# A change to a kernel

A Trainium2 kernel in raw Bass. Each change is traced through the code before it is run; then its result is given, and at the end why.

## The inputs

From the reference program:

~~~python
D_MODEL = 1024
BATCH = 1
SEQ = 256
DEPTH = 1
D_CONV = D_MODEL
CONV_WIDTH = 3
N_HEADS = 16
HEAD_DIM = 64
D_ATTN = N_HEADS * HEAD_DIM
ATTN_PATTERNS = ((128, 1), (512, 4), (2048, 16))
QB = 128
IN_COLS = 4 * D_CONV + 4 * D_ATTN + 2 * D_MODEL
EPS = 1e-6
DEPTH_2 = 2
N_MEM = 256
MAIN_W = 3 * D_MODEL // 4
N_HEADS_2 = MAIN_W // HEAD_DIM
MEM_HEADS = 4
MEM_W = D_MODEL - MAIN_W
MEM_HEAD_DIM = MEM_W // MEM_HEADS
MIX_W = MAIN_W + MEM_W
NSA_KV_HEADS = 1
NSA_KV_W = NSA_KV_HEADS * HEAD_DIM
CMP_LEN = 32
CMP_STRIDE = 16
CMP_HIDDEN = 4 * HEAD_DIM
SLC_BLOCK = 64
SLC_TOPK = 16
WINDOW = 512
NSA_Q_CHUNK = 64
FORCE_SCORE = 1.0e4
MOBA_BLOCK = 256
MOBA_TOPK = 3
MOBA_Q_CHUNK = 8
REL_BUCKETS = 32
REL_MAX_DIST = 128
D_FF = 2816
CONV_W = 3
N_A = DEPTH_2 // 2
N_B = DEPTH_2 - N_A
ALPHA = (2.0 * DEPTH_2) ** 0.25
BETA = (8.0 * DEPTH_2) ** -0.25
LN_EPS = 1e-5
NEG_INF = -1e30
TINY = 1e-30
A_IN = sum(A_IN_SIZES)
B_IN_SIZES = (MAIN_W, MEM_W)
B_IN = sum(B_IN_SIZES)
def setup_inputs(seed=0):
    out = dict(first_inputs(seed))
    for name, value in second_inputs(seed + 1).items():
        if name != "x":
            out[name + "_2"] = value
    return out
def setup_inputs(seed=0):
    import zlib
    import numpy as np
    out = dict(_drawn_inputs(seed))
    spreads = {}
    factors = {'norm_g': 3.77,
     'b_merge': 8.0,
     'final_g': 2.834,
     'a_cmp_pe_k_2': 8.0,
     'a_cmp_w1_k_2': 3.04,
     'a_cmp_w2_k_2': 3.168,
     'a_cmp_pe_v_2': 5.93,
     'a_w_mem_kv_2': 2.859,
     'b_w_mem_kv_2': 2.878,
     'ffn_conv_b_2': 8.0}
    for name, (base, spread) in spreads.items():
        noise = np.random.default_rng([zlib.crc32(name.encode()), seed]).standard_normal(out[name].shape)
        drawn = base * np.exp(spread * noise) if base else spread * noise
        out[name] = jnp.asarray(drawn.astype(out[name].dtype))
    for name, factor in factors.items():
        out[name] = (out[name] * factor).astype(out[name].dtype)
    return out
~~~

## The kernel

This version passes the check below. Parts that the changes do not touch are left out, as marked.

~~~python
from contextlib import ExitStack
import numpy as np
import concourse.bass as bass
from concourse import mybir
F32 = mybir.dt.float32
F32R = mybir.dt.float32r
BF16 = mybir.dt.bfloat16
ALU = mybir.AluOpType
ACT = mybir.ActivationFunctionType
AX = mybir.AxisListType
P = 128
T = 256
NT = T // P
D = 1024
# ... lines 15 to 17 left out
PAIRS2 = 6
NCMP = 15
# ... lines 20 to 27 left out
BIASW = 384
RELW = 512
CAUSAL = P + T
RING = 3
PER1 = 9
B_FIRST = KT
B_MIX = B_FIRST + PAIRS1 * PER1
B_KM0 = B_MIX + 3 * KT
B_NSA = B_KM0 + 2
# ... lines 37 to 47 left out
QUERY_BLOCK = (0, 1, 3, 5, 6, 7)
FILL_BLOCK = (2, 4, 8, 9)
PAIR_BANK = (5, 6, 4, 5, 6, 7, 6, 6, 6, 6)
FETCHED = {nm: (0, 1, 2, 3, 4, 5) if nm in ("n0", "n3") else (4, 5, 0, 1, 2, 3)
           for nm in ("n0", "n1", "n2", "n3", "n4")}
# ... lines 53 to 55 left out
WARM_PAIR = 6
WARM_SCORES = 4
def cmp_block(n):
    return B_CMP + n + n // 2
# ... lines 60 to 72 stand in the diff
    return before + 1
DEEP = 6
SLOT_SHIFT = 80
B_DEEP = B_KM0
def home_of(b):
    if b < B_DEEP:
        return b % RING
    m = (b - B_DEEP) % DEEP
    return RING + m if m < RING else (B_DEEP + m) % RING
def loads_of(b):
    if b < B_DEEP:
        return b // RING + 1
    earlier = len(range(home_of(b), B_DEEP, RING)) if home_of(b) < RING else 0
    return earlier + (b - B_DEEP) // DEEP + 1
def loads_per(b, blocks):
    return blocks // (RING if b < B_DEEP else DEEP)
class Chain:
    def __init__(self, engine, sem, per=0):
        self.engine, self.sem, self.per, self.n, self.i = engine, sem, per, 0, 0
    def begin(self, i):
        self.i, self.n = i, 0
    def link(self, instruction):
        self.n += 1
        instruction.then_inc(self.sem, 1)
        self.engine.wait_ge(self.sem, self.i * self.per + self.n if self.per else self.n)
    def end(self):
        assert self.n == self.per, self.n
def build_program(nc, a):
    ctx = ExitStack()
    with ctx:
        def sb(name, shape, dt=F32):
            return ctx.enter_context(nc.sbuf_tensor("sb_" + name, shape, dt))
# ... lines 105 to 107 left out
        bank = [two_banks[n // 2][:, n % 2 * 512:(n % 2 + 1) * 512] for n in range(4)]
# ... lines 109 to 111 left out
        raw = [sb(f"raw{n}", [P, KT, P]) for n in range(RING)]
        wh = [sb(f"wh{n}", [P, KT, P], F32R) for n in range(RING)]
        wl = [sb(f"wl{n}", [P, KT, P], F32R) for n in range(RING)]
        x_tok = sb("x_tok", [P, NT, D])
        z = sb("z", [P, NT, D])
# ... lines 117 to 123 stand in the diff
        flat = [sb(name, [P, 2 * KT * T + SLOT_SHIFT + 48], F32R) for name in ("mixh", "mixl")]
        mixh, mixl = [f[:, 0:2 * KT * T].rearrange("p (c k t) -> p c k t", c=2, k=KT) for f in flat]
        gates = sb("gates", [P, 2, KT, T])
# ... lines 127 to 134 left out
        bias = sb("bias", [P, 2, BIASW])
# ... lines 136 to 143 left out
        vm = sb("vm", [P, NT, T])
# ... lines 145 to 165 left out
        ident = sb("ident", [P, P])
        zeros = sb("zeros", [P, 512], BF16)
        relb = sb("relb", [33, 2 * PAIRS2])
# ... lines 169 to 174 stand in the diff
        relf = sc[0:2 * PAIRS2, 1, 0, :]
        hid_rows = sc[0:16, 1, 1, :]
        raw += [a4.rearrange("p a (b c) -> p (a b) c", c=P) for a4 in
                (gates[:, 0, 0:4, :], t_dg[:, :, :], gates[:, 0, 4:8, :])]
        for n in (2, 3, 0):
            place = slice(n * D + SLOT_SHIFT, (n + 1) * D + SLOT_SHIFT)
# ... lines 181 to 187 left out
        split_h, split_l, used = sem("split_h"), sem("split_l"), sem("used")
        gains_in, kv_free = sem("gains_in"), sem("kv_free")
        consts_in, ident_up, set_up = sem("consts_in"), sem("ident_up"), sem("set_up")
        dch, ach, pch = sem("dve_chain"), sem("act_chain"), sem("pool_chain")
# ... lines 192 to 197 left out
        S = {}
        norms = ["n0", "n1", "n2", "n3", "n4", "n5"]
        per_norm = {"sum": 2, "mean": 2, "var": 2, "rstd": 2, "z": 4, "x": 2, "half": 2, "off": 2,
                    "turned": KT, "xf": 6, "xf_act": 2, "xh": KT, "xl": KT}
        first_norm = {"sum": 1, "mean": 2, "x": 1, "half": 1, "off": 2}
# ... lines 203 to 209 left out
        def turned_x(nm, k):
            bk = bank[{"n0": (0, 1, 2, 3), "n3": (0, 1, 2, 4)}.get(nm, (4, 5, 6, 7))[k // 2]]
            return bk[:, (k % 2) * T:(k % 2 + 1) * T]
        def norm_wait(engine, nm, what, count):
            before = norms.index(nm) - first_norm.get(what, 0)
            engine.wait_ge(S[nm, what], before * per_norm[what] + count)
# ... lines 216 to 230 left out
            S["p3", what] = sem(f"p3_{what}")
# ... lines 232 to 235 left out
        def _(sp):
# ... lines 237 to 251 left out
            with sp.Fori(1, B_DEEP // RING) as i:
                for n in range(RING):
                    sp.wait_ge(split_l, i * RING + (n - RING + 1))
                    load(i * RING + n, n)
            for b in range(B_DEEP // RING * RING, B_DEEP):
                sp.wait_ge(split_l, b - RING + 1)
# ... lines 258 to 277 left out
            for n in range(2):
                cols = slice(n * 512, (n + 1) * 512)
                norm_wait(sp, "n5", "z", 3 + n)
                sp.dma_start(a["out"][0, P:2 * P, cols], x_tok[:, 1, cols]).then_inc(out_done, 16)
            sp.wait_ge(out_done, 16 * 3)
        @block.gpsimd
        def _(pool):
            chain = Chain(pool, pch)
            pool.memset(half[:, :], -0.5).then_inc(set_up, 1)
            chain.link(pool.memset(ident[:, :], 0.0))
            pool.affine_select(out=ident[:, :], in_=ident[:, :], compare_op=ALU.not_equal, fill=1.0,
# ... lines 289 to 291 left out
            pool.wait_ge(set_up, 6)
            def rstd(nm, t, eps):
                norm_wait(pool, nm, "var", t + 1)
                var, share = st[:, 6 + t:7 + t], 1.0 / D
# ... lines 296 to 303 stand in the diff
                    pool.dma_start(gb[:, 1, :], shift.partition_broadcast(P)).then_inc(gb_in, 16)
            def alibi(i):
                if not isinstance(i, int) or i:
                    pool.wait_ge(S["p1", "max"], i * 4)
                pool.dma_start(bias[:, :, 0:T], a["alibi"][bass.ds(i, 1)].rearrange(
                    "a p (h c) -> p (a h) c", h=2)).then_inc(S["p1", "bias_in"], 16)
            for t in range(NT):
                rstd("n0", t, EPS_RMS)
# ... lines 312 to 326 left out
            def relative(ph, i, per):
                if i > 0:
                    pool.wait_ge(S[ph, "max"], i * per)
                pool.dma_start(bias[:, :, :], skewed_rows(i)).then_inc(S[ph, "bias_in"], 16)
# ... lines 331 to 336 left out
            for i in range(PAIRS2):
# ... lines 338 to 348 left out
                for h in range(2):
                    for t in range(NT):
                        c = 8 + 2 * h + t
                        p = prc[i % 2][:, t, h, 0:NCMP]
                        pool.tensor_scalar(p, p, rg[:, c:c + 1], None, ALU.mult).then_inc(S["p3", "prob_pool"], 1)
# ... lines 354 to 369 left out
        def _(act):
            chain = Chain(act, ach)
            def make_high(b, more=0, slot=None):
                act.wait_ge(landed[home_of(b)], (loads_of(b) + more) * 16)
                act.activation(wh[slot_of(b) if slot is None else slot][:, :, :], raw[home_of(b)][:, :, :], ACT.Copy).then_inc(split_h, 1)
            def refill(i, b, per=RING):
                if isinstance(i, int):
                    i, b = 0, b + per * i
                    if b + RING >= N_BLOCKS:
                        return
                    act.wait_ge(used, used_before(b + RING))
                    make_high(b + RING)
                    return
                act.wait_ge(used, i * per + (b + 1))
                make_high(b + RING, i * loads_per(b + RING, per), slot_of(b + RING + per))
            def norm_var(nm, centred, soon=None):
                for t in range(1 if nm == "n4" else NT):
                    norm_wait(act, nm, "mean" if centred else "sum", t + 1)
                    if t:
                        norm_wait(act, nm, "var", t)
                    act.activation(sq[:, :], z[:, t, :], ACT.Square,
                                   bias=st[:, 4 + t:5 + t] if centred else 0.0,
                                   accum_out=st[:, 6 + t:7 + t]).then_inc(S[nm, "var"], 1)
                    if t == 0 and soon is not None:
                        refill(0, soon)
            def norm_high(nm, g, b):
                shift = [0.0 if b is None else gbt[:, b, k:k + 1] for k in range(KT)]
                for k in range(KT):
# ... lines 398 to 400 left out
                    act.activation(xh[:, k, :], turned_x(nm, k), ACT.Identity, scale=gbt[:, g, k:k + 1],
                                   bias=shift[k]).then_inc(S[nm, "xh"], 1)
                for k in (6, 7):
                    act.activation(xf[:, k, :], turned_x(nm, k), ACT.Identity, scale=gbt[:, g, k:k + 1],
                                   bias=shift[k]).then_inc(S[nm, "xf_act"], 1)
            def exps(ph, branch, h, causal=True, to=pr):
                for t in range(NT):
                    c = branch * 4 + h * 2 + t
                    cols = s384(t) if causal else slice(t * T, (t + 1) * T)
# ... lines 410 to 412 left out
            for t in range(NT):
                act.wait_ge(x_in[t], 16)
                act.activation(z[:, t, :], x_tok[:, t, :], ACT.Square,
                               accum_out=st[:, 6 + t:7 + t]).then_inc(S["n0", "var"], 1)
            act.wait_ge(gains_in, 16)
            def raw_high(k):
# ... lines 419 to 422 left out
                act.activation(xh[:, k, :], xf[:, k, :], ACT.Copy).then_inc(S["n0", "xh"], 1)
# ... lines 424 to 437 left out
            act.activation(t_d[:, :], bank[0][:, 0:T], ACT.Copy).then_inc(spread_s, 1)
            act.wait_ge(consts_in, 16 * 7)
            act.activation(bmh[:, :, :], bm[:, :, :], ACT.Copy, scale=0.5).then_inc(ach, 1)
            chain.n += 1
            act.wait_ge(ach, chain.n)
            def scaled_high(k):
                act.wait_ge(used, k + 1)
                act.wait_ge(p1_xm, k + 1)
                act.activation(xh[:, k, :], xf[:, k, :], ACT.Copy).then_inc(p1_xh, 1)
# ... lines 447 to 450 left out
            norm_wait(act, "n0", "rstd", 2)
# ... lines 452 to 454 left out
            def first(i):
                def made(p):
                    act.wait_ge(used, i * PER1 + (B_FIRST + p + 1))
# ... lines 458 to 464 left out
                act.activation(k_s[:, :], bank[1][:, 0:T], ACT.Copy).then_inc(S["p1", "free_act"], 1)
                again(1)
                made(2)
                act.activation(t_a[:, :], bank[2][:, 0:T], ACT.Copy).then_inc(S["p1", "free_act"], 1)
# ... lines 469 to 480 left out
                act.activation(t_c[:, :], bank[2][:, 0:T], ACT.Tanh, scale=0.5).then_inc(S["p1", "tz"], 1)
                again(5)
                made(6)
                act.activation(t_d[:, :], bank[0][:, 0:T], ACT.Tanh, scale=0.5).then_inc(S["p1", "ta"], 1)
# ... lines 485 to 489 left out
                act.activation(gates[:, 0, bass.ds(i, 1), :], bank[1][:, 0:T].unsqueeze(1), ACT.Tanh,
                               scale=0.5, bias=bmh[:, 0, bass.ds(i, 1)]).then_inc(S["p1", "free_act"], 1)
# ... lines 492 to 496 left out
                act.activation(gates[:, 1, bass.ds(i, 1), :], bank[2][:, 0:T].unsqueeze(1), ACT.Tanh,
                               scale=0.5, bias=bmh[:, 1, bass.ds(i, 1)]).then_inc(S["p1", "free_act"], 1)
# ... lines 499 to 502 left out
            def merge(i, buf=0):
                act.wait_ge(S["p2", "m"], i + 1)
                act.activation(mh[:, buf, :], t_c[:, :], ACT.Copy, scale=0.5).then_inc(S["p2", "mh"], 1)
            for j in range(KT // 2):
# ... lines 507 to 515 left out
                if j:
                    act.wait_ge(used, b + 5)
# ... lines 518 to 524 left out
                if j < 2:
                    part = slice(j * KT // 2, (j + 1) * KT // 2)
                    act.activation(memh[:, part, :], memf[:, part, :], ACT.Copy).then_inc(mem_h, 1)
# ... lines 528 to 530 left out
            def memory_keys(b):
                act.wait_ge(used, b + 2)
                for n in range(2):
                    act.activation(km[:, n, :], bank[2 + n][:, 0:T], ACT.Copy).then_inc(kv_free, 1)
# ... lines 535 to 539 left out
            def pt_evac(ph, want, dst, src):
                act.wait_ge(S[ph, "turned"], want)
                act.activation(dst, src, ACT.Copy).then_inc(S[ph, "pt_act"], 1)
# ... lines 543 to 568 left out
            act.wait_ge(used, b + 2)
            act.activation(ks2[0:DH, CMP:], bank[1][0:DH, 0:T], ACT.Copy).then_inc(S["p3", "free_act"], 1)
            act.activation(ks2[DH:P, CMP:], bank[1][0:DH, 0:T], ACT.Copy).then_inc(S["p3", "free_act"], 1)
            act.activation(kw2[0:DH, :], bank[1][DH:P, 0:T], ACT.Copy).then_inc(S["p3", "free_act"], 1)
            act.activation(kw2[DH:P, :], bank[1][DH:P, 0:T], ACT.Copy).then_inc(S["p3", "free_act"], 1)
            refill(0, b + 1)
            act.wait_ge(S["p3", "blk"], 1)
            act.activation(blkh[:, :, :, :], blk[:, :, :, :], ACT.Copy).then_inc(S["p3", "blkh"], 1)
            refill(0, b + 2)
            refill(0, b + 3)
            act.wait_ge(S["p3", "gate_in"], 1)
            act.activation(t_c[:, 72:144], t_c[:, 0:72], ACT.Tanh, scale=0.5).then_inc(S["p3", "free_act"], 1)
            def queries(i):
                n = QUERY_BLOCK[i]
# ... lines 583 to 592 stand in the diff
                    refill(0, pair_at(n))
# ... lines 594 to 600 stand in the diff
            for h in range(2):
                act.activation(vc[32 * h:32 * h + 16, :], bank[3][0:16, 192:256], ACT.Copy
                               ).then_inc(S["p3", "cmp"], 1)
            def branch_exps(i, br, heads=(0, 1)):
                for h in heads:
                    act.wait_ge(S["p3", "max"], i * 12 + (br * 4 + 2 * h + 2))
                    exps("p3", br, h, to=prs[i % 2])
            def compressed_exps(i):
# ... lines 609 to 611 left out
                for h in range(2):
                    for t in range(NT):
                        c = 8 + 2 * h + t
                        act.activation(prc[i % 2][:, t, h, 0:NCMP], scc[:, h, t, 0:NCMP], ACT.Exp,
                                       bias=mx[:, c:c + 1], scale=-1.0, accum_out=den[:, c:c + 1]
# ... lines 617 to 622 left out
            def nsa(i):
# ... lines 624 to 638 left out
                    memory_exps("pm3", 0)
                if i + 4 < PAIRS2:
                    queries(i + 4)
# ... lines 642 to 647 stand in the diff
            norm_var("n2", True, B_KM)
            refill(0, B_KM + 1)
            norm_high("n2", 2, 3)
            memory_keys(B_KM)
            def ffn(ph, layer, b0):
                def base(i, c):
                    act.activation(t_a[:, :], bank[2 * c][:, 0:T], ACT.Identity,
                                   bias=convf[:, layer, bass.ds(i, 1), 3], scale=convf[:, layer, bass.ds(i, 1), 2]
# ... lines 656 to 659 left out
                def high(i, c):
                    act.wait_ge(S[ph, "m"], i + 1)
                    act.activation(mh[:, c, :], t_c[:, :], ACT.Copy).then_inc(S[ph, "mh"], 1)
                def products(j):
# ... lines 664 to 668 left out
                    act.wait_ge(used, j * 6 + (b + 1))
# ... lines 670 to 675 left out
                    act.wait_ge(used, j * 6 + (b + 3))
# ... lines 677 to 683 left out
                    if not first:
                        act.wait_ge(used, j * 6 + (b + 5))
# ... lines 686 to 699 left out
            act.wait_ge(used, B_VM + 2)
# ... lines 701 to 703 left out
            act.wait_ge(used, B_QK)
            act.activation(v_both[:, 1, 0:512], bank[6][:, :], ACT.Copy).then_inc(v_up[1], 1)
            refill(0, B_QK - 1)
            def moba(i):
                b = B_QK + 2 * i
                act.wait_ge(used, b + 1)
                act.activation(q_s[:, :], bank[0][:, 0:T], ACT.Copy, scale=-0.125
                               ).then_inc(S["p5", "free_act"], 1)
                refill(0, b)
                act.wait_ge(used, b + 2)
                act.activation(k_s[:, :], bank[1][:, 0:T], ACT.Copy).then_inc(S["p5", "free_act"], 1)
# ... lines 715 to 725 left out
            for n in range(2):
                act.wait_ge(used, b + 1 + n)
                act.activation(qall[:, PAIRS2 + n, :], bank[n][:, 0:T], ACT.Copy, scale=-0.125
# ... lines 729 to 731 left out
            pt_evac("p5", 2 * PAIRS2 - 1, pt[:, 0, 0, 0:CAUSAL], bank[5][:, 0:CAUSAL])
            refill(0, b + 1)
            o_high("p5", PAIRS2 - 1, PAIRS2 - 1, 7)
# ... lines 735 to 740 stand in the diff
            for n in range(2):
                act.wait_ge(S["f1", "m"], FT - 1 + n)
                act.activation(two_banks[n][:, :], gb[:, n, :], ACT.Copy).then_inc(final_rows, 1)
            norm_var("n5", True)
        @block.vector
        def _(dve):
            chain = Chain(dve, dch)
            def make_low(b, more=0, slot=None):
                slot = slot_of(b) if slot is None else slot
# ... lines 750 to 752 left out
            def refill(i, b, per=RING):
                if isinstance(i, int):
                    i, b = 0, b + per * i
                    if b + RING >= N_BLOCKS:
                        return
                    make_low(b + RING)
                    return
                make_low(b + RING, i * per, slot_of(b + RING + per))
            def low(dst, src, high, s):
                dve.tensor_tensor(dst, src, high, ALU.subtract).then_inc(s, 1)
            def norm_x(nm, g, b, between={}):
                def fetch(k):
# ... lines 765 to 769 left out
                    if b is None:
                        dve.tensor_scalar(xf[:, k, :], ps, gbt[:, g, k:k + 1], None, ALU.mult
                                          ).then_inc(S[nm, "xf"], 1)
                    else:
                        dve.tensor_scalar(xf[:, k, :], ps, gbt[:, g, k:k + 1], gbt[:, b, k:k + 1],
                                          ALU.mult, ALU.add).then_inc(S[nm, "xf"], 1)
# ... lines 776 to 800 left out
            def norm_sum(nm, last_block, alpha, centred, x_from, fill=(), soon=None):
                fill = list(fill)
# ... lines 803 to 808 left out
                def mean(t, parts):
                    if parts == 1:
                        ins = dve.tensor_scalar(st[:, 4 + t:5 + t], st[:, t:t + 1], -1.0 / D, None, ALU.mult)
                    else:
                        ins = dve.tensor_scalar(st[:, 4 + t:5 + t], st[:, t:t + 1], st[:, 2:3], -1.0 / D,
                                                ALU.add, ALU.mult)
                    ins.then_inc(S[nm, "mean"], 1)
                def gained_last(t):
                    dve.wait_ge(final_rows, 1)
                    norm_wait(dve, nm, "mean", t + 1)
# ... lines 819 to 821 left out
                norm_wait(dve, nm, "half", 1)
                ins = add_up(0, slice(0, D), 0)
# ... lines 824 to 826 left out
                else:
                    ins.then_inc(S[nm, "sum"], 1)
                if nm == "n5":
                    gained_last(0)
                norm_wait(dve, nm, "half", 2)
                if nm == "n4":
                    for n in range(2):
                        cols = slice(n * D // 2, (n + 1) * D // 2)
                        if n:
                            dve.wait_ge(used, last_block + 1)
                        chain.link(dve.scalar_tensor_tensor(out=z[:, 1, cols], in0=x_tok[:, 1, cols], scalar=alpha,
                                                            in1=ysum[1][:, cols], op0=ALU.mult, op1=ALU.add))
                        chain.link(dve.bn_stats(pieces[:, 6 * n:6 * n + 6], z[:, 1, cols]))
                    norm_wait(dve, nm, "mean", 1)
                    dve.bn_aggr(moments[:, :], pieces[:, :]).then_inc(S[nm, "mean"], 1)
                    norm_wait(dve, nm, "mean", 2)
                    norm_wait(dve, nm, "var", 1)
                    dve.sem_inc(S[nm, "var"], 1)
                else:
                    chain.link(add_up(1, slice(0, D // 2), 2))
                    dve.wait_ge(used, last_block + 1)
                    ins = add_up(1, slice(D // 2, D), 1)
                if nm == "n4":
                    pass
                elif centred:
                    chain.link(ins)
                    mean(1, 2)
                else:
                    ins.then_inc(S[nm, "sum"], 1)
                if nm == "n5":
                    def shifted_last(t, cols):
                        norm_wait(dve, nm, "off", t + 1)
                        norm_wait(dve, nm, "rstd", t + 1)
                        dve.wait_ge(final_rows, 2)
                        return dve.scalar_tensor_tensor(out=x_tok[:, t, cols], in0=x_tok[:, t, cols],
                                                        scalar=st[:, 10 + t:11 + t], in1=two_banks[1][:, cols],
                                                        op0=ALU.mult, op1=ALU.add)
                    shifted_last(0, slice(0, D)).then_inc(S[nm, "z"], 2)
                    gained_last(1)
# ... lines 866 to 874 stand in the diff
                            dve.tensor_scalar(part, part, moments[:, 0:1], st[:, 10 + t:11 + t],
                                              ALU.subtract, ALU.mult).then_inc(S[nm, "z"], 1)
                        elif centred:
                            dve.tensor_scalar(part, part, st[:, 4 + t:5 + t], st[:, 10 + t:11 + t],
                                              ALU.add, ALU.mult).then_inc(S[nm, "z"], 1)
                        else:
                            dve.tensor_scalar(part, part, st[:, 10 + t:11 + t], None,
                                              ALU.mult).then_inc(S[nm, "z"], 1)
                    if t == 0 and soon is not None:
                        refill(0, soon)
                    if t == NT - 1:
                        for b in fill:
                            refill(0, b)
            def gained(nm, t):
                dve.wait_ge(gb_in, 16 + 32 * (norms.index(nm) - 1))
                return dve.tensor_tensor(x_tok[:, t, :], z[:, t, :], gb[:, 0, :], ALU.mult)
# ... lines 891 to 898 left out
            def score_min(ph, branch, h, src, guard, lead=0, turned=True):
                dve.sem_inc(seen, 1)
                for t in range(NT):
                    c = branch * 4 + h * 2 + t
                    keys = slice(P, T) if t == 0 else slice(0, T)
                    add = bias[:, h, keys]
                    if turned:
                        add = bias[:, h, BIASW - keys.stop:BIASW - keys.start][:, ::-1]
                    cols = slice(s384(t).start + lead * (t + 1), s384(t).stop + lead * (t + 1))
# ... lines 908 to 910 left out
            def scale_probs(ph, branch, h, factor, causal=True, p=pr):
                for t in range(NT):
                    c = branch * 4 + h * 2 + t
                    cols = s384(t) if causal else slice(t * T, (t + 1) * T)
                    dve.tensor_scalar(p[:, branch, h, cols], p[:, branch, h, cols],
                                      factor[:, c:c + 1], None, ALU.mult).then_inc(S[ph, "prob"], 1)
# ... lines 917 to 933 left out
            def scaled(k):
                norm_wait(dve, "n0", "xl", k + 1)
                dve.tensor_tensor(xf[:, k, :], xf[:, k, :], t_d[:, :], ALU.mult).then_inc(p1_xm, 1)
            def scaled_low(k):
                dve.wait_ge(used, k + 1)
# ... lines 939 to 950 left out
            for t in range(NT):
                norm_wait(dve, "n0", "rstd", t + 1)
# ... lines 953 to 970 left out
            norm_wait(dve, "n0", "rstd", 1)
            dve.tensor_scalar(v_all[:, 0, :], ysum[0][:, :], st[:, 10:11], None, ALU.mult).then_inc(v_up[0], 1)
# ... lines 973 to 976 left out
            def first(i):
                def made(p):
                    dve.wait_ge(used, i * PER1 + (B_FIRST + p + 1))
# ... lines 980 to 1014 left out
                dve.scalar_tensor_tensor(out=t_f[:, :], in0=t_c[:, :], scalar=1.0, in1=bank[2][:, 0:T],
                                         op0=ALU.add, op1=ALU.mult).then_inc(S["p1", "free_dve"], 1)
                dve.wait_ge(S["p1", "free_dve"], i * 4 + 8)
                dve.scalar_tensor_tensor(out=t_e[:, :], in0=t_f[:, :], scalar=0.5, in1=t_b[:, :],
                                         op0=ALU.mult, op1=ALU.mult).then_inc(S["p1", "yc"], 1)
# ... lines 1020 to 1022 left out
                dve.scalar_tensor_tensor(out=t_f[:, :], in0=t_d[:, :], scalar=1.0, in1=bank[0][:, 0:T],
                                         op0=ALU.add, op1=ALU.mult).then_inc(S["p1", "free_dve"], 1)
# ... lines 1025 to 1030 left out
                dve.scalar_tensor_tensor(out=t_g[:, :], in0=bank[7][:, 0:T], scalar=0.5, in1=t_f[:, :],
                                         op0=ALU.mult, op1=ALU.mult).then_inc(S["p1", "ya"], 1)
# ... lines 1033 to 1042 left out
            def part_c(i, b, c):
                dve.wait_ge(used, b)
# ... lines 1045 to 1049 left out
            def part_a(i, b, c):
                dve.wait_ge(used, b)
# ... lines 1052 to 1059 left out
            def part_low(i, c):
                dve.wait_ge(S["p2", "mh"], i + 1)
                dve.scalar_tensor_tensor(out=ml[:, c, :], in0=t_c[:, :], scalar=0.5, in1=mh[:, c, :].bitcast(F32),
                                         op0=ALU.mult, op1=ALU.subtract).then_inc(S["p2", "ml"], 1)
# ... lines 1064 to 1135 left out
            dve.wait_ge(used, b + 1)
            chain.link(dve.memset(blk[:, :, :, :], 0.0))
            for s in range(2):
                for par in range(2):
                    src = bank[0][s * DH:(s + 1) * DH, 0:T].rearrange("p (n l) -> p l n", l=16)
                    for lo in range(2):
                        dst = blk[par * DH:(par + 1) * DH, s, 8 * lo:8 * lo + 8, 0:NCMP]
                        taps = pe_kv[par * DH:(par + 1) * DH, s, 8 * lo:8 * lo + 8].unsqueeze(2)
                        ins = dve.tensor_tensor(dst, src[:, par:16:2, lo:lo + NCMP],
                                                taps.to_broadcast([DH, 8, NCMP]), ALU.add)
                        if (s, par, lo) != (1, 1, 1):
                            ins.then_inc(S["p3", "parts"], 1)
            ins.then_inc(S["p3", "blk"], 1)
# ... lines 1149 to 1152 left out
            dve.wait_ge(used, b + 4)
# ... lines 1154 to 1156 left out
            dve.tensor_copy(v_s[:, :, :], vg[:, :, 0:P]).then_inc(S["p3", "free_dve"], 1)
            refill(0, b + 3)
            dve.wait_ge(S["p3", "free_act"], 5)
            dve.tensor_scalar(g_nsa[:, :, :], t_c[:, 72:144].rearrange("p (t g) -> p t g", t=NT), 0.5, 0.5,
                              ALU.mult, ALU.add).then_inc(S["p3", "gate"], 1)
            def filler(i):
                n = FILL_BLOCK[i]
                bk = bank[PAIR_BANK[n]]
                dve.wait_ge(used, pair_at(n) + 1)
# ... lines 1166 to 1181 stand in the diff
                        first_key = (P if t == 0 else 0) + CMP_LEN - 1
                        last_at = BIASW - 1 - (first_key + CMP_STRIDE * (NCMP - 1))
                        dve.tensor_tensor_reduce(
                            scc[:, h, t, 0:NCMP], bank[h][:, (CMP + P) * t:(CMP + P) * t + NCMP],
                            bias[:, h, last_at:BIASW - first_key:CMP_STRIDE][:, ::-1],
                            1.0, NO_KEY, ALU.add, ALU.min, mx[:, c:c + 1]).then_inc(S["p3", "max"], 1)
            def branch_probs(i, n):
                gate = g_nsa[:, :, i * 6:i * 6 + 6].rearrange("p t (h r) -> p r h t", r=3)
                c = slice(4 * n, 4 * n + 4)
                dve.wait_ge(S["p3", "exp"], i * 12 + 4 * n + 4)
                chain.link(dve.tensor_scalar(deng[:, c], den[:, c], TINY, None, ALU.max))
                chain.link(dve.reciprocal(rden[:, c], deng[:, c]))
                if i and n:
                    dve.wait_ge(S["p3", "prob_pool"], 8 * (i - 1) + 4 * n)
                dve.tensor_tensor(rg[:, c].rearrange("p (h t) -> p h t", h=2),
                                  rden[:, c].rearrange("p (h t) -> p h t", h=2),
                                  gate[:, (1, 2, 0)[n]], ALU.mult).then_inc(S["p3", "rg"], 1)
# ... lines 1199 to 1202 left out
            def windowed(i):
                dve.wait_ge(S["p3", "rg"], 3 * i + 2)
                for h in range(2):
                    for t in range(NT):
                        c = 4 + 2 * h + t
                        p = prs[i % 2][:, 1, h, s384(t)]
                        dve.tensor_scalar(p, p, rg[:, c:c + 1], None, ALU.mult).then_inc(S["p3", "prob_last"], 1)
# ... lines 1210 to 1222 stand in the diff
            branch_probs(0, 0)
            for h in range(2):
                selected(0, h)
            for n in (1, 2):
                branch_probs(0, n)
            def nsa(i):
# ... lines 1229 to 1232 left out
                def compressed_out():
                    dve.wait_ge(S["p3", "turned"], i * 5 + 5)
                    for t in range(NT):
# ... lines 1236 to 1246 stand in the diff
                    selected(i + 1, 0)
                    if not early:
                        for h in range(2):
                            window_out(h)
                        branch_probs(i + 1, 1)
                        compressed_out()
# ... lines 1253 to 1260 stand in the diff
                else:
                    memory_softmax("pm3", 0)
                    for h in range(2):
# ... lines 1264 to 1274 stand in the diff
            norm_sum("n2", B_KM - 1, ALPHA, True, "n1", soon=B_KM)
            norm_x("n2", 2, 3)
            refill(0, B_KM + 1)
            def ffn(ph, layer, b0, nm):
                cf = Chain(dve, dchf[layer], 1)
                def taps(i, c):
                    cf.begin(i)
                    dve.wait_ge(S[ph, "base"], i + 1)
                    cf.link(dve.scalar_tensor_tensor(out=t_a[:, 1:T], in0=bank[2 * c][:, 0:T - 1],
                                                     scalar=convf[:, layer, bass.ds(i, 1), 1], in1=t_a[:, 1:T],
                                                     op0=ALU.mult, op1=ALU.add))
                    dve.scalar_tensor_tensor(out=t_a[:, 2:T], in0=bank[2 * c][:, 0:T - 2],
                                             scalar=convf[:, layer, bass.ds(i, 1), 0], in1=t_a[:, 2:T],
                                             op0=ALU.mult, op1=ALU.add).then_inc(S[ph, "free_a"], 1)
                    cf.end()
                def gated(i, b, c):
                    dve.wait_ge(used, b)
                    dve.wait_ge(S[ph, "g"], i + 1)
                    dve.tensor_tensor(t_c[:, :], bank[2 * c + 1][:, 0:T], t_b[:, :], ALU.mult
# ... lines 1294 to 1332 left out
            dve.wait_ge(used, B_QK)
# ... lines 1334 to 1370 left out
        def _(pe):
            def stationary(slot, out, mov_h, mov_l, k0=0, k1=KT, split=0, made=None):
# ... lines 1373 to 1382 left out
                if k1 == KT:
                    last.then_inc(used, 1)
            def two_stationary(b, nm):
# ... lines 1386 to 1392 left out
                for k in range(KT):
                    x_ready(nm)(k)
                    for n in range(2):
                        last = pe.matmul(bank[n][:, 0:T], wh[slot_of(b + n)][:, k, :], xl[:, k, :],
                                         start=False, stop=k == KT - 1)
                        if k == KT - 1:
                            last.then_inc(used, 1)
            def wide(slot, part, bk, sh, sl, tiles=(0, 1)):
# ... lines 1401 to 1410 left out
                if tiles[-1] == NT - 1:
                    last.then_inc(used, 1)
            def x_rows(nm, slot, parts, out, n_first=False):
# ... lines 1414 to 1425 left out
                last.then_inc(used, 1)
# ... lines 1427 to 1444 left out
            def row(slot, th, tl, start, stop, bank7_read=None):
                for t in range(NT):
                    last = row_tile(slot, th, tl, t, start, stop, bank7_read)
                last.then_inc(used, 1)
            def last_rows(b, first, second, half, first_made=(), second_made=()):
# ... lines 1450 to 1456 left out
                row_tile(slot_of(b + 1), *second, 0, False, True).then_inc(half, 1)
# ... lines 1458 to 1471 left out
            def turn_x(nm, t):
                for k in range(KT):
                    if k % 4 == 0:
                        norm_wait(pe, nm, "z", 2 * t + k // 4 + 1)
                    ins = pe.transpose(turned_x(nm, k)[:, t * P:(t + 1) * P], z[:, t, k * P:(k + 1) * P], ident[:, :])
                    if t == NT - 1:
                        ins.then_inc(S[nm, "turned"], 1)
            def scores(outs, q, k, s, lead=0):
                for t in range(NT):
                    cols = slice(s384(t).start + lead * t, s384(t).stop + lead * (t + 1))
# ... lines 1482 to 1504 left out
            for t in range(NT):
                pe.wait_ge(x_in[t], 16)
                for k in range(KT):
                    ins = pe.transpose(turned_x("n0", k)[:, t * P:(t + 1) * P], x_tok[:, t, k * P:(k + 1) * P],
# ... lines 1509 to 1636 left out
            def pair_block(n):
                ready(pair_at(n) + 1)
                bk = bank[PAIR_BANK[n]]
# ... lines 1640 to 1687 left out
            pe.wait_ge(S["p3", "fill"], 1)
# ... lines 1689 to 1698 left out
            def nsa(i):
                if i + 1 < PAIRS2:
                    pair_scores(i + 1)
                else:
                    pe.wait_ge(S["p3", "max"], 12 * PAIRS2)
                    pe.wait_ge(S["p3", "fill"], 1)
                    memory_scores("pm3", 0)
                pair_turn(i, 0)
                if i == 0:
                    pe.wait_ge(S["p3", "fill"], 2)
# ... lines 1709 to 1712 left out
                else:
                    pe.wait_ge(S["p3", "fill"], 3)
# ... lines 1715 to 1779 left out
            pe.wait_ge(S["p3", "fill"], 3)
# ... lines 1781 to 1794 left out
            norm_wait(pe, "n3", "mean", 1)
# ... lines 1796 to 1841 left out
                stationary(slot_of(b + n), bank[n][:, 0:T], xm, xml)
            moba_turn(PAIRS2 - 1)
            pe.wait_ge(fa, 2 * PAIRS2 + 2)
            memory_scores("pm5", 0)
            moba_out(PAIRS2 - 1)
            finish("pm5", "p5", B_ROWS1, S["n4", "half"])
            warm_up(WARM_SETUP)
            for t in range(NT):
                turn_x("n4", t)
            ffn("f1", B_FFN1, "n4")
def _columns(w, c0, width=P):
    k = w.shape[0] // P
    part = w.reshape(k, P, -1)[:, :, c0:c0 + width]
    return part.transpose(1, 0, 2)
def _stream(v):
# ... lines 1857 to 1896 left out
    fill = [_columns(aw, qm), _columns(aw, qm + P)] + wide(kv_a[:, T:2 * T])
# ... lines 1898 to 1900 left out
        add(fill[FILL_BLOCK.index(n)] if n in FILL_BLOCK else _columns(aw, QUERY_BLOCK.index(n) * P))
# ... lines 1902 to 1986 left out
~~~

## The check

Each version is built for the chip and then run in the instruction-level simulator with its race detector on. The run must end, and the outputs must be finite and agree with the reference within bounds. A version can fail by a data race, a semaphore race, a deadlock, NaN or inf, wrong values, a read of memory that it has not written, or a refusal by the build. The simulator fills memory that was never written with NaN and refuses most reads of bytes that still belong to an earlier tile. The race detector takes semaphore waits and drains, with what follows from them, as order. Queue order serves between TensorE's matmuls and transposes, except in the row-tile case below; on another engine it does not order a compute instruction's write after an earlier compute instruction's read, whatever the distance. It also counts as data races, when nothing orders them, two engines on one PSUM bank and 32-partition quadrant, reads included; two matmuls from different row tiles of one tiling mode into one bank and quadrant; and two Pool instructions in which different Q7 cores both read or both write the same 16 partitions, the cores being counted from each operand's start partition. A wait on an engine's compute instruction covers its earlier compute instructions. Most reads of SBUF or PSUM bytes last written under another tensor's name are refused, padding included.

## Change 1, to the kernel above

~~~diff
--- before.py
+++ after.py
@@ -60,13 +60,14 @@
 def pair_at(n):
     return B_CMP + 3 * n + 2 if n < CMP_BLOCKS // 2 else B_CMP + CMP_BLOCKS + n
 EXTRA = {b + n: RING + n for b, count in ((B_KM0, 3), (B_KM, 2), (B_VM, 2), (B_FFN1, 2)) for n in range(count)}
+EXTRA.update({pair_at(4): RING, pair_at(5): RING + 1, pair_at(9): RING})
 def slot_of(b):
     if b in EXTRA:
         return EXTRA[b]
     return (b - sum(e < b for e in EXTRA)) % RING
 def used_before(b):
     if b in EXTRA:
-        return B_KM0 - 3
+        return max([e + 1 for e in EXTRA if e < b and EXTRA[e] == EXTRA[b]], default=B_KM0 - 3)
     before = b - RING
     while sum(n not in EXTRA for n in range(before, b)) < RING:
         before -= 1
@@ -117,7 +118,6 @@
         bm = sb("bm", [P, 2, KT])
         bmh = sb("bmh", [P, 2, KT])
         st = sb("st", [P, 16])
-        pieces, moments = sb("pieces", [P, 12]), sb("moments", [P, 2])
         xh = sb("xh", [P, KT, T], F32R)
         xl = sb("xl", [P, KT, T], F32R)
         gb = sb("gb", [P, 2, D])
@@ -169,6 +169,8 @@
         convw = sb("convw", [P, KT, 4])
         convf = sb("convf", [P, 2, FT, 4])
         half = sb("half", [P, 1])
+        pieces, moments = sb("pieces", [P, 12]), sb("moments", [P, 2])
+        shift_0 = sb("shift_0", [P, 1])
         xf = pt[:, :, :, :].rearrange("p b a (s t) -> p (b a s) t", s=2)
         blk = pt[:, 0, 0, :].rearrange("p (s l n) -> p s l n", s=2, l=16)
         onehot = sc[0:33, 0, 0, :]
@@ -296,8 +298,11 @@
                 if nm == "n4" and t:
                     var, share = moments[:, 1:2], 1.0
                 chain.link(pool.tensor_scalar(st[:, 8 + t:9 + t], var, share, eps, ALU.mult, ALU.add))
-                pool.tensor_tensor(st[:, 10 + t:11 + t], st[:, 8 + t:9 + t], half[:, :],
-                                   ALU.pow).then_inc(S[nm, "rstd"], 1)
+                ins = pool.tensor_tensor(st[:, 10 + t:11 + t], st[:, 8 + t:9 + t], half[:, :], ALU.pow)
+                if nm == "n4" and t == 0:
+                    chain.link(ins)
+                    ins = pool.tensor_tensor(shift_0[:, :], st[:, 4:5], st[:, 10:11], ALU.mult)
+                ins.then_inc(S[nm, "rstd"], 1)
             def load_gb(gain, shift):
                 pool.dma_start(gb[:, 0, :], gain.partition_broadcast(P)).then_inc(gb_in, 16)
                 if shift is not None:
@@ -583,10 +588,14 @@
                 act.wait_ge(used, pair_at(n) + 1)
                 act.activation(qall[:, i, :], bank[PAIR_BANK[n]][:, 0:T], ACT.Copy, scale=-0.125
                                ).then_inc(S["p3", "q"], 1)
-                refill(0, pair_at(n))
+                if n != 5:
+                    refill(0, pair_at(5 if n == 3 else n))
             for n in range(4):
                 refill(0, cmp_block(2 * n))
                 refill(0, cmp_block(2 * n + 1))
+                if n == 3:
+                    refill(0, pair_at(3))
+                    refill(0, pair_at(4))
                 if n in QUERY_BLOCK:
                     queries(QUERY_BLOCK.index(n))
                 else:
@@ -594,7 +603,6 @@
             act.wait_ge(S["p3", "hid_in"], 1)
             act.activation(hid[:, :, :, :], bank[3][:, 0:64].rearrange("p (s h n) -> p s h n", s=2, h=2),
                            ACT.Gelu_apprx_tanh).then_inc(S["p3", "hid"], 1)
-            refill(0, pair_at(4))
             act.wait_ge(S["p3", "w2"], 1)
             act.activation(ks2[0:DH, 0:CMP], bank[3][0:DH, 128:144], ACT.Copy).then_inc(S["p3", "cmp"], 1)
             act.activation(ks2[DH:P, 0:CMP], bank[3][0:DH, 128:144], ACT.Copy).then_inc(S["p3", "cmp"], 1)
@@ -642,6 +650,10 @@
                 elif i < 4:
                     refill(0, pair_at(6 + i))
                 o_high("p3", i, i, 7)
+                if i == 3:
+                    act.wait_ge(used, pair_at(9) + 1)
+                    act.activation(vm[:, :, :], bank[PAIR_BANK[9]][:, :].rearrange("p (t c) -> p t c", t=NT),
+                                   ACT.Copy).then_inc(S["p3", "fill"], 1)
             for i in range(PAIRS2):
                 nsa(i)
             finish("pm3", B_ROWS0)
@@ -735,6 +747,11 @@
             memory_exps("pm5", 0)
             finish("pm5", B_ROWS1)
             norm_var("n4", True)
+            norm_wait(act, "n4", "rstd", 1)
+            for n in range(2):
+                cols = slice(n * 512, (n + 1) * 512)
+                act.activation(z[:, 0, cols], z[:, 0, cols], ACT.Identity, scale=st[:, 10:11],
+                               bias=shift_0[:, :]).then_inc(S["n4", "z"], 1)
             norm_high("n4", 6, 7)
             ffn("f1", 1, B_FFN1)
             act.wait_ge(gb_in, 16 + 32 * 4)
@@ -866,9 +883,11 @@
                     for n in range(2):
                         shifted_last(1, slice(n * 512, (n + 1) * 512)).then_inc(S[nm, "z"], 1)
                     return
-                for t in range(NT):
+                for t in range(1 if nm == "n4" else 0, NT):
                     norm_wait(dve, nm, "rstd", t + 1)
                     norm_wait(dve, nm, "mean" if centred else "sum", t + 1)
+                    if nm == "n4":
+                        norm_wait(dve, nm, "z", 2)
                     for n in range(2):
                         part = z[:, t, n * 512:(n + 1) * 512]
                         if nm == "n4" and t:
@@ -1166,16 +1185,15 @@
                 if i < 2:
                     dve.tensor_scalar(qall[:, PAIRS2 + i, :], bk[:, 0:T], -0.125, None, ALU.mult
                                       ).then_inc(S["p3", "fill"], 1)
-                elif i == 3:
-                    dve.tensor_copy(vm[:, :, :], bk[:, :].rearrange("p (t c) -> p t c", t=NT)
-                                    ).then_inc(S["p3", "fill"], 1)
-                refill(0, pair_at(n))
-            def branch_mins(i):
+                refill(0, pair_at({4: 5, 8: 7}.get(n, n)))
+            def branch_mins(i, between=None):
                 dve.wait_ge(S["p3", "bias_in"], i * 16 + 16)
                 for br in range(2):
                     for h in range(2):
                         dve.wait_ge(S["p3", "s"], i * 4 + (2 * br + h + 1))
                         score_min("p3", br, h, bank[2 * br + h], NO_KEY, CMP if br == 0 else 0)
+                if between is not None:
+                    between()
                 for h in range(2):
                     for t in range(NT):
                         c = 8 + 2 * h + t
@@ -1210,13 +1228,14 @@
             for n in range(4):
                 refill(0, cmp_block(2 * n))
                 if n == 3:
+                    refill(0, cmp_block(2 * n + 1))
                     dve.wait_ge(used, cmp_block(2 * n + 1) + 1)
                     dve.tensor_copy(hid_rows, bank[3][0:16, :]).then_inc(S["p3", "hid_out"], 1)
-                refill(0, cmp_block(2 * n + 1))
+                refill(0, cmp_block(2 * n + 1) if n < 3 else pair_at(3))
                 if n == FILL_BLOCK[0]:
                     filler(0)
                 else:
-                    refill(0, pair_at(n))
+                    refill(0, pair_at(4 if n == 3 else n))
             filler(1)
             dve.wait_ge(S["p3", "gate"], 1)
             branch_mins(0)
@@ -1236,11 +1255,11 @@
                         dve.tensor_copy(ptc[0:32 + NCMP, t * P:(t + 1) * P], bank[4 + t][0:32 + NCMP, CAUSAL:]
                                         ).then_inc(S["p3", "pt_dve"], 1)
                 if i + 1 < PAIRS2:
-                    branch_mins(i + 1)
                     early = i in (0, 4)
-                    if early:
+                    def both_windows():
                         for h in range(2):
                             window_out(h)
+                    branch_mins(i + 1, both_windows if early else None)
                     branch_probs(i + 1, 0)
                     if early:
                         compressed_out()
@@ -1253,8 +1272,6 @@
                     selected(i + 1, 1)
                     if early:
                         branch_probs(i + 1, 1)
-                    if i == 0:
-                        refill(0, pair_at(QUERY_BLOCK[3]))
                     branch_probs(i + 1, 2)
                     if i + 1 == PAIRS2 - 1:
                         windowed(i + 1)
@@ -1264,11 +1281,13 @@
                         window_out(h)
                     compressed_out()
                     memory_probs("pm3", 0)
-                if i + 4 < PAIRS2:
-                    refill(0, pair_at(QUERY_BLOCK[i + 4]))
-                elif i < 4:
+                if i == PAIRS2 - 4:
                     filler(i)
+                elif i in (1, 3):
+                    refill(0, pair_at(6 if i == 1 else 8))
                 o_low("p3", i, i, 7)
+                if i == PAIRS2 - 1:
+                    refill(0, pair_at(9))
             for i in range(PAIRS2):
                 nsa(i)
             finish("pm3", B_ROWS0)
~~~

### Trace

1. Hunks in order.
- `EXTRA` gains `pair_at(4)` and `pair_at(9)` in weight slot 3 and `pair_at(5)` in slot 4. `used_before` changes for extras.
- `pieces` and `moments` are declared later; `shift_0` [P,1] is new.
- Pool `rstd`: for n4, t=0, one extra link and a product.
- ACT `queries`, the n loop and the hidden-layer lines: refills move.
- ACT `nsa`, i=3: copies bank 6 to `vm` and increments `fill`.
- ACT n4: scales z tile 0. DVE starts its n4 loop at t=1 and waits on `z`.
- DVE `filler`, the n loop and `nsa`: refills move; filler(3) goes.
- DVE `branch_mins`: takes a callback for the windows.

2. Block numbers, relative to B_CMP with CMP_BLOCKS = 8. `cmp_block(0..7)` gives 0,1,3,4,6,7,9,10. Pairs 0..9 are 2,5,8,11,12,13,14,15,16,17. The extras are now 12 (slot 3), 13 (slot 4) and 17 (slot 3). Three extras are added and RING = 3, so slots after block 17 keep their old values.

3. Do the ACT refills still make blocks in order? n=0: 0,1, then queries(0): 2. n=1: 3,4,5. n=2: 6,7 and 8. n=3: 9,10, new 11 and 12, then queries(2) with n==3 refills pair 5 = 13. queries(3) has n=5 and refills nothing. nsa(0): queries(4), 14. nsa(1): 15. nsa(2): `pair_at(6 + i)` = 16. nsa(3): 17. Every number from 0 to 17 appears once and in order.

4. DVE must match. n=0: 0,1,2. n=1: 3,4,5. n=2: 6,7, filler(0) 8. n=3: 9, then 10 before the wait, 11 by `if n < 3 else pair_at(3)`, 12 by `pair_at(4 if n == 3 else n)`. filler(1), n=4, maps to pair 5 = 13. nsa(1): pair 6 = 14. nsa(2): filler(2), n=8, maps to pair 7 = 15. nsa(3): pair 8 = 16. nsa(5): 17. The removed nsa(0) refill of pair 5 is the one that filler(1) now does. The sequences agree.

5. Slot reuse. Block 12 waits for B_KM0+1 and block 13 for B_KM0+2, the last users of slots 3 and 4. Block 14: the three earlier non-extras are 11,10,9, so used ≥ 10. Block 15: used ≥ 11. Block 16: used ≥ 12, already required by queries(2). Block 17: slot 3, waits used ≥ 13. Blocks 18, 19, 20: 15, 16, 17. B_KM now waits for pair 9, and B_VM for B_KM. Each is the previous holder's completion count.

6. Does an early refill block its own producer? On DVE, refill(10) makes block 13, whose ACT half waits only for B_KM0+2; it stands before `dve.wait_ge(used, cmp_block(2 * n + 1) + 1)` without needing it. refill(12) makes 15, needing used 11, which that wait already established. filler(1) makes 16, needing ACT past used 12, and it waits itself for 13. PE needs block 17 by nsa(3); DVE makes it in nsa(1), after ACT made the high part in nsa(0). Block 20 comes after `o_low("p3", 5, ...)`, before the row phase. The raw ring is six deep, so block 20's load needs only block 14 split. No cycle shows.

7. Are slots 3 and 4 free during the pairs? They are 1024-column windows of the two `flat` tensors, placed by `for n in (2, 3, 0)`: columns 2128–3152 and 3152–4176 of 4224, that is half c=1. `o_high` and `o_low` bodies are left out. Evidence from the printed lines: B_KM's two blocks already took slots 3 and 4 with only the weak bound B_KM0-3, while the row blocks before it were still reading the layer's outputs. That fits outputs in half c=0. The deciding lines are not printed.

8. `fill` now has two incrementing engines. DVE gives 1 and 2; ACT gives 3 after `act.wait_ge(used, pair_at(9) + 1)`. PE waits for fill ≥ 2 in nsa(0), while pair 9 comes about nsa(3), so ACT's increment follows the first two. No wait can be met by the wrong one. PE's wait for 3 is in the else branch; ACT reaches its increment after o_high of pair 3, which needs nothing from PE's nsa(4).

9. Bank 6 read by ACT: ordered after PE's pair 9 by `used`, and PE's later use is behind `pe.wait_ge(S["p3", "fill"], 3)`. DVE's old read is removed, and filler(2) reads nothing. ACT may read PSUM and write SBUF F32. The split into [P,NT,T] covers 512 columns, one bank.

10. Pool n4. `shift_0` = st[4]·st[10] = (−mean)·rstd. st[4] comes from DVE's `mean`; ACT's Square waits for it, and Pool waits for `var`, so the read is ordered. st[10] is closed by `chain.link(ins)`, a running count. The `rstd` increment sits on the product, so rstd ≥ 1 covers both. `shift_0` is written before its only reader.

11. ACT n4: `Identity` with scale st[10] and bias `shift_0` gives (z − mean)·rstd, the former value. In-place write after ACT's own Square read: queue order alone would not do on ACT, but rstd follows var, which is on that Square. DVE's writes of z tile 0 precede `mean`.

12. `z` increments: ACT gives 2 for tile 0; DVE does `norm_wait(dve, nm, "z", 2)` before its two. PE's waits for 1,2,3,4 each have one source. DVE's later `gained` reads of z tile 0 follow that same wait. Pool's read of st[4] is covered for the n5 rewrite, since DVE waited rstd 2.

13. Starting at t=1 skips `if t == 0 and soon is not None`. Is a refill lost? DVE's n4 call is left out. ACT's twin is `norm_var("n4", True)` with no `soon`, whereas n2 passes B_KM on both engines; refills must match, so none is expected there. `fill` runs at t = NT−1 as before.

14. `branch_mins(i + 1, both_windows ...)` for i = 0 and 4 puts window_out between max count 12(i+1)+8 and the last four. A hang needs the window turn of pair i to wait for compressed minima of i+1. `branch_exps(i, 1)` waits only i·12+8, available before the callback. The order between `compressed_exps(i + 1)` and the window evacuation is in left-out lines. Turn outputs read here sit in bank 4+t, compressed scores in banks 0 and 1, so no printed bank need ties them. `both_windows` is defined before its call.

15. Space: `shift_0` adds 4 bytes per partition before padding; the total cannot be formed. `pieces` and `moments` are still declared before first use.

16. Weighing: refill orders, slot bounds, the split `fill` and the n4 handover all close on printed lines. The riskiest new access is weights of blocks 12, 13 and 17 in `flat` half c=1, closed as reuse by `max([e + 1 ...])` but as to outputs only by inference. Second is the moved window callback, a possible hang only through unseen lines. The forecast is a pass.

Verdict before the run: it passes the check (chance of passing: 77 in 100).

### Result

The version failed with a data race.

~~~text
PsumBankConflict: PSUM bank conflict (core 0): PE WRITE(ysum1) and the earlier DVE READ(ysum1) both use PSUM bank 6, partitions 0-31, and nothing orders them: the earlier instruction is DVE instruction #1086 and engine PE is only synchronized with DVE instructions through #1085.
Prior Instruction I-3225 : DVE TensorScalarPtr wait:S[norm_half]>=8 out=[dt.float32@sb_z_set+1024:[[2048, 128], [1, 512]]] in=[dt.float32@sb_x_tok_set+1024:[[2048, 128], [1, 512]], 1.4142135623730951, dt.float32@ysum1_set:[[1024, 128], [1, 512]]] op0=AluOpType.mult reverse0=False op1=AluOpType.add reverse1=False apply_transpose=False is_tensor_scalar_addr=False is_scalar_tensor_tensor=True is_tensor_tensor_scan=False negate_second_output=False  update:S[dve_chain]++1
Current Instruction I-7332 :  PE Matmult wait:S[norm_z]>=18 out=[dt.float32@ysum1_set:[[1024, 128], [1, 128]]] in=[dt.float32@sb_ident_set:[[128, 128], [1, 128]], dt.float32@sb_z_set+512:[[2048, 128], [1, 128]]] start_tensor_calc=True stop_tensor_calc=True is_transpose=True tile_size=(128, 128) tile_position=(0, 0) 
~~~

## Trying a fix

The message says that the current instruction, PE's transpose for n4, writes `ysum1` (bank 6) after `S[norm_z]>=18`, while DVE instruction #1086, the tile-1 `scalar_tensor_tensor` into `z[:, 1, 0:512]`, may still read that bank. PE is synchronized with DVE only through #1085. 18 is 4·4 + 2: tile 0, `k` = 4, and `turned_x` gives bank 6 there, bank 7 at `k` = 6. Before the change DVE made both tile-0 `z` increments after its tile-1 sums. The added ACT loop makes them after `rstd` 1, which covers tile 0 alone. Bank 7's read, behind `used`, has the same gap. A repair must order each read before the transposes into its bank in the second half of `turn_x`. `mean` 2, from `bn_aggr`, follows both. Waiting there keeps ACT's early scaling and the first four transposes early.

~~~diff
--- before.py
+++ after.py
@@ -1491,4 +1491,6 @@
             def turn_x(nm, t):
                 for k in range(KT):
+                    if nm == "n4" and t == 0 and k == 4:
+                        norm_wait(pe, nm, "mean", 2)
                     if k % 4 == 0:
                         norm_wait(pe, nm, "z", 2 * t + k // 4 + 1)
~~~

The wait resolves to 2·2 + 2 = 6 on `mean`, reached by `bn_aggr` after both linked `ysum[1]` reads, so banks 6 and 7 are free before PE writes them. DVE needs only the row blocks' `half` and `used` increments, which PE issues before `turn_x`, so no cycle arises. Banks 4 and 5 stay ordered through `mean` 1 and `rstd`. The remaining risk is a later fault in f1 or n5, or in left-out lines, that this stop hid. Chance of passing: 88 in 100.

The patched version passed the check.

The run confirms the repair: the check ends without this conflict or another. The patched version was not run on a chip. The patch cures the fault and keeps ACT's scaling of tile 0. It gives up a possible overlap: the tile-0 transposes into bank 6 now also wait for the second tile-1 sum and `bn_aggr`, though only bank 7 needs that sum. ACT could instead wait for `mean` 2 before its second scaling and `z` increment (not run); that would also hold back the scaling, and bank 6 would still wait for the second sum. That DVE needs only `half` and `used` from PE before `bn_aggr` rested partly on left-out lines; the run ended, so no cycle arose.

## Why change 1 failed

The deciding rule comes from the check and from the Trainium skill's PSUM page: two engines on one bank and quadrant need an order between them. Before the change, PE inherited that order from `z`, since DVE alone incremented it for n4. A chip could be harmed too, depending on timing. By that page an overlap in time raises a hardware error, and colliding reads mostly return wrong data. If PE comes first, DVE reads transposes instead of sums (not run).

The trace in hindsight. Step 12 went wrong. It said "PE's waits for 1,2,3,4 each have one source" and stopped at the counts. It assumed that a `z` increment means the same whichever engine gives it, and never asked which earlier DVE reads PE had been inheriting from it. Step 11 looked at z tile 0 in SBUF, and no step placed `turned_x("n4", k)` against `ysum[1]`. Step 16 then repeated the error by saying that the n4 handover closes on printed lines.

The printed code shows the gap. `in1=ysum[1][:, cols]` stands after `norm_wait(dve, nm, "half", 2)`, and in the failing version PE's `turn_x` has no wait but `z`. The new `norm_wait(dve, nm, "z", 2)` orders DVE after ACT, the wrong direction for PE.

Step 7 also misstates a range: columns 3152–4176 run past half c=1, which ends at 4096, into the padding. The refill and slot counts of steps 2 to 6 recount correctly.

To carry over. When a semaphore increment moves to another engine, list every earlier read and write of the old engine that its waiters relied on, PSUM banks about to be overwritten included, and find what orders each one now.
